# A change to a kernel

A Trainium2 kernel in Tile. Each change is traced through the code before it is run; then its result is given, and at the end why.

## The inputs

From the reference program:

~~~python
D_MODEL = 1024
BATCH = 1
SEQ = 512
DEPTH = 1
CTX_LEN = 256
GRID_W = 64
EPS = 1e-6
HG_HEADS = 4
HG_DK = 128
HG_DV = 128
HG_KDIM = HG_HEADS * HG_DK
HG_WIDTH = HG_HEADS * HG_DV
CHUNK = 32
HY_WIDTH = 512
HY_SHORT = 3
HY_EMB = 33
HY_FILTER_HIDDEN = 64
HY_FILTER_SCALE = 0.05
HY_DECAY_TARGET = 1e-2
HY_FAST_PCT = 0.3
HY_SLOW_PCT = 1.5
SPLIT_POINTS = (HG_KDIM, 2 * HG_KDIM, 3 * HG_KDIM, 3 * HG_KDIM + HG_WIDTH,
                3 * HG_KDIM + 2 * HG_WIDTH, 3 * HG_KDIM + 2 * HG_WIDTH + 3 * HY_WIDTH)
IN_WIDTH = 3 * HG_KDIM + 2 * HG_WIDTH + 3 * HY_WIDTH + 2 * D_MODEL
N_GROUPS = 4
EXPERTS_PER_GROUP = 8
TOP_K = 2
D_EXPERT = 512
kernel_name = "hybrid_hgrn2_hyena_hmoe_dit_block"
F32 = jnp.float32
~~~

The reference program's inputs, by name, type and shape:

~~~text
x: float32 [1, 512, 1024]
c: float32 [1, 1024]
ctx: float32 [1, 256, 1024]
c_ctx: float32 [1024]
ada_w: float32 [1, 1024, 6144]
ada_b: float32 [1, 6144]
norm1_g: float32 [1, 1024]
norm2_g: float32 [1, 1024]
w_in: float32 [1, 1024, 6144]
hgrn_lb: float32 [2, 2, 512]
hgrn_norm_g: float32 [1, 128]
hy_conv_w: float32 [1, 3, 1536]
hy_conv_b: float32 [1, 1536]
hy_filt_w1: float32 [1, 33, 64]
hy_filt_b1: float32 [1, 64]
hy_filt_freq1: float32 [1, 64]
hy_filt_w2: float32 [1, 64, 64]
hy_filt_b2: float32 [1, 64]
hy_filt_freq2: float32 [1, 64]
hy_filt_w3: float32 [1, 64, 1024]
hy_d: float32 [1, 512]
w_proj_a: float32 [1, 512, 1024]
w_proj_b: float32 [1, 512, 1024]
w_out: float32 [1, 1024, 1024]
moe_router_g_w: float32 [1, 1024, 4]
moe_router_g_b: float32 [1, 4]
moe_router_e_w: float32 [1, 4, 1024, 8]
moe_router_e_b: float32 [1, 4, 8]
moe_w_gate: float32 [1, 4, 8, 1024, 512]
moe_w_up: float32 [1, 4, 8, 1024, 512]
moe_w_down: float32 [1, 4, 8, 512, 1024]
final_norm_g: float32 [1024]
~~~

## The kernel

This version passes the check below. Parts that the changes do not touch are left out, as marked.

~~~python
import math
from contextlib import ExitStack
import concourse.bass as bass
import concourse.tile as tile
from concourse import mybir
from concourse.bass import ds
from concourse._compat import with_exitstack
F32 = mybir.dt.float32
F32R = mybir.dt.float32r
BF = mybir.dt.bfloat16
I32 = mybir.dt.int32
AF = mybir.ActivationFunctionType
OP = mybir.AluOpType
AX = mybir.AxisListType
P = 128
T = 512
NT = 4
TC = 256
D = 1024
KD = 8
H = 4
EPS = 1e-6
NE = 32
CAP = 64
NEXTRA = 15
NA = 19
NB = 23
NJ = 14
NU = 3
N8 = 10
FIX = 4
# ... lines 32 to 34 left out
PRIO = 150
LEAD = 2
BIG = 16
LAG = 4
NV = 5
TWO_PI_HI = 6.28125
TWO_PI_LO = 2.0 * math.pi - 6.28125
MAGIC = 12582912.0
C_ID, C_MF, C_MD, C_ONE, C_TRI, C_TOK, C_I8, C_I32, C_HALF, C_N = 0, 128, 256, 288, 416, 544, 548, 556, 588, 590
@with_exitstack
def kernel_body(ctx: ExitStack, tc: tile.TileContext, a, out, dbg=None):
    nc = tc.nc
    V, G = nc.vector, nc.gpsimd
    dbg = dbg or {}
    PSUM = bass.MemoryType.PSUM
    NOSYNC = mybir.DependencyInfo(mybir.DependencyClass.NoSync, mybir.DependencyReason.DATA)
    def dump(name, tile_ap, idx=None):
        if name in dbg:
            dst = dbg[name] if idx is None else dbg[name][idx]
            nc.sync.dma_start(dst, tile_ap)
    const = ctx.enter_context(tc.tile_pool(name="const", bufs=1))
    dram = ctx.enter_context(tc.tile_pool(name="dram", bufs=1, space=bass.MemoryType.DRAM))
    pp = ctx.enter_context(tc.tile_pool(name="pp", bufs=1, space=PSUM))
    base = ctx.enter_context(tc.tile_pool(name="base", bufs=1))
    mid = ctx.enter_context(tc.tile_pool(name="mid", bufs=1))
    front = ExitStack()
    fp = front.enter_context(tc.tile_pool(name="front", bufs=1))
    def ps_mm(shape=(P, 512)):
        return pp.tile(list(shape), F32, name="ps_mm", tag="mm", bufs=4)
    def ps_t(shape=(P, 512)):
        return pp.tile(list(shape), F32, name="ps_t", tag="t", bufs=4)
    def th(name, shape=(P, 512), dt=F32):
        return fp.tile(list(shape), dt, name=name, tag="h", bufs=NB)
    def tj(name, shape=(P, 512), dt=F32):
        return fp.tile(list(shape), dt, name=name, tag="j", bufs=NJ)
    def ts(name, shape=(P, 512), dt=F32):
        return fp.tile(list(shape), dt, name=name, tag="s", bufs=3)
    def ta(name, shape=(P, 2, 512), dt=F32):
        return mid.tile(list(shape), dt, name=name, tag="a", bufs=NA)
    def unit(name, shape, dt=F32):
        return base.tile(list(shape), dt, name=name, tag="w8", bufs=NU)
    gate, users = [None], []
    def act(o, i, f, **kw):
        r = nc.scalar.activation(o, i, f, **kw)
        if f not in (AF.Copy, AF.Identity, AF.Square):
            users.append(r)
            if gate[0] is not None:
                tc.add_manual_dep(r.ins, gate[0].ins.name, NOSYNC, reason="activation table")
        return r
    def act_set(name):
        p = nc.scalar.preload_act_table_set(name)
        for r in users:
            tc.add_manual_dep(p.ins, r.ins.name, NOSYNC, reason="activation table")
        users.clear()
        gate[0] = p
    EXPLN, SIGM, SILU = "natural_log_exp_and_others", "sigmoid_and_others", "silu_and_others"
    def mm(o, l, r, start=True, stop=True):
        nc.tensor.matmul(o, l, r, start=start, stop=stop)
    def mm3(o, l, r, start, stop):
        mm(o, l[1], r[0], start, False)
        mm(o, l[0], r[1], False, False)
        mm(o, l[0], r[0], False, stop)
    def split(view, shape):
        hi = fp.tile(list(shape), F32R, name="wh", tag="wh", bufs=2)
        lo = fp.tile(list(shape), F32R, name="wl", tag="wl", bufs=2)
        act(hi, view, AF.Copy)
        V.tensor_sub(lo, view, hi)
        return hi, lo
    def later(r):
        return tc.keep_in_program_order(r)
    cst = const.tile([P, C_N], F32, name="cst")
# ... lines 106 to 110 left out
    cT = const.tile([P, 2, KD], F32, name="cT")
# ... lines 112 to 120 left out
    eps_t = const.tile([P, 1], F32, name="eps_t")
# ... lines 122 to 138 left out
    zero = const.tile([P, 512], BF, name="zero")
    V.memset(zero, 0.0)
    def warm(n):
        p = ps_t()
        for i in range(n):
            mm(p, zero[:, 0:P], zero)
    V.tensor_copy(fw[0:33, 0, 64:P], fw[0:33, 0, 0:64])
    V.tensor_copy(fw[0:64, 1, 64:P], fw[0:64, 1, 0:64])
    pf = const.tile([P, 4], F32, name="pf")
    prm = const.tile([P, P], F32, name="prm")
    def cw(w, n):
        return prm[:, w * 12 + n:w * 12 + n + 1]
    def cb(n):
        return prm[:, 36 + n:37 + n]
    def hyd(n):
        return prm[:, 48 + n:49 + n]
    ng = prm[:, 68:69]
    xs_d = dram.tile([T, D], F32, name="xs_d")
    mrow_d = dram.tile([4, D], F32, name="mrow_d")
    ada_v = a["ada_w"][0].rearrange("(p k) n -> p k n", k=KD)
    w_in_v = a["w_in"][0].rearrange("(k p) n -> p k n", p=P)
    def columns2(c0, c1):
        w = unit("wi", (P, 2, KD, P))
        nc.sync.dma_start(w[:, 0], w_in_v[:, :, c0:c0 + P])
        nc.sync.dma_start(w[:, 1], w_in_v[:, :, c1:c1 + P])
        return w[:, 0], w[:, 1]
    def columns(c0):
        w = unit("wi", (P, KD, 256))
        nc.sync.dma_start(w, w_in_v[:, :, c0:c0 + 256])
        return w[:, :, 0:P], w[:, :, P:2 * P]
    xts = []
# ... lines 170 to 188 left out
    def ada_row(k):
        for j in range(4):
            mm(pada[32 * j:32 * j + 32], ccs[:, k, :], aws[k][:, j * 512:(j + 1) * 512], k == 0, k == KD - 1)
# ... lines 192 to 200 left out
    ccs = const.tile([P, KD, 32], F32, name="ccs")
# ... lines 202 to 205 left out
    def sin_layer(ps, b, f, nm):
        x = tj(nm + "a")
        V.tensor_scalar(x, ps, pf[:, b:b + 1], pf[:, f:f + 1], op0=OP.add, op1=OP.mult)
        n = tj(nm + "n")
        V.tensor_scalar(n, x, 1.0 / (2.0 * math.pi), MAGIC, op0=OP.mult, op1=OP.add)
        V.tensor_scalar(n, n, MAGIC, None, op0=OP.subtract)
        V.scalar_tensor_tensor(x, n, -TWO_PI_HI, x, op0=OP.mult, op1=OP.add)
        V.scalar_tensor_tensor(x, n, -TWO_PI_LO, x, op0=OP.mult, op1=OP.add)
        V.tensor_scalar(x, x, 3.1415925, -3.1415925, op0=OP.min, op1=OP.max)
        s = tj(nm + "s")
        act(s, x, AF.Sin)
        return s
# ... lines 218 to 228 left out
    def rstd_of(x, nm, junk, n=D):
        ss = const.tile([P, 1], F32, name=nm + "s", tag="st", bufs=8)
        act(junk, x, AF.Square, accum_out=ss)
        act(ss, ss, AF.Ln, scale=1.0 / n, bias=eps_t)
        r = const.tile([P, 1], F32, name=nm + "r", tag="st", bufs=8)
        act(r, ss, AF.Exp, scale=-0.5)
        return r
    hp, hm, xn = [], [], []
    def filters(m):
        for j, (dst, nm) in enumerate(((hp, "hp"), (hm, "hm"))):
            ph = ps_t()
            mm(ph, h2f[:, m * P:(m + 1) * P], w3[:, j])
            x = tj(f"{nm}{m}")
            V.tensor_mul(x, ph, dec[m])
            dst.append(x)
    def normed(i):
        r = rstd_of(xts[i], "x", th("junk", (P, D), BF))
        xn.append(ta("xn", (P, D)))
        V.tensor_scalar(xn[i], xts[i], r, None, op0=OP.mult)
    def dft_steps(b, srcs_c, srcs_s, new, r, hold=False):
        for cs, src in ((0, srcs_c), (2, srcs_s)):
            p2 = []
            for par in range(2):
# ... lines 252 to 255 left out
                if par == 0:
                    yield
            if hold and cs:
                yield
            o = th("dto")
            act(o, p2[1], AF.Copy)
# ... lines 262 to 267 left out
            r += [x, y]
            yield
    def dft(b, srcs_c, srcs_s, new):
        r = []
        for _ in dft_steps(b, srcs_c, srcs_s, new, r):
            pass
        return r
    def new_a():
        t = ta("spec")
        return t[:, 0], t[:, 1]
# ... lines 278 to 305 left out
    VLO = (0, 2, 4, 6)
    def turned(k, pool):
        p = pool()
        for i in range(NT):
            nc.tensor.transpose(p[:, i * P:(i + 1) * P], xn[i][:, k * P:(k + 1) * P], ident)
        return p
# ... lines 312 to 320 left out
    gc = const.tile([P, 2, KD], F32, name="gc")
    sc = const.tile([P, 2, KD], F32, name="sc")
    def by_k(x):
        return x.rearrange("p (j k) -> p k j", k=4)
    def shift_scale(j):
        V.tensor_add(by_k(sc[:, j]), pc[:, :, 0, :, j], by_k(prm[:, 81:89]))
        V.tensor_add(by_k(gc[:, j]), pc[:, :, 1, :, j], by_k(prm[:, 89:97]))
        V.scalar_tensor_tensor(gc[:, j], gc[:, j], 1.0, prm[:, 73:81], op0=OP.add, op1=OP.mult)
# ... lines 329 to 332 left out
    ws = [[fp.tile([P, KD, P], F32R, name=n, tag=n, bufs=2) for n in ("wh", "wl")] for w in firsts]
    pair = [ps_mm() for w in ws]
    def high(j):
        act(ws[j][0], firsts[j], AF.Copy)
    def low(j, eng):
        eng.tensor_sub(ws[j][1], firsts[j], ws[j][0])
    def partial(j, k):
        hi, lo = ws[j]
        mm3(pair[j], (hi[:, k], lo[:, k]), (hT[k][:, 0], hT[k][:, 1]), k == 0, k == KD - 1)
    raw = []
    def ready(k):
        if k + 5 < KD:
            pre.append(turned(k + 5, (ps_t, ps_mm, ps_t)[k]))
        raw.append(ts("hraw"))
        g, s = gc[:, 0, k:k + 1], sc[:, 0, k:k + 1]
        V.tensor_scalar(raw[k], pre[k], g, s, op0=OP.mult, op1=OP.add)
        hT.append(ta("hT", dt=F32R))
        act(hT[k][:, 0], pre[k], AF.Identity, scale=g, bias=s)
    def rest(k):
        (V if k in VLO else G).tensor_sub(hT[k][:, 1], raw[k], hT[k][:, 0])
# ... lines 353 to 372 left out
    def parts_of(w):
        return split(w, (P, KD, P))
    def times_x(w):
        p = ps_mm()
        for k in range(KD):
            mm3(p, (w[0][:, k], w[1][:, k]), (hT[k][:, 0], hT[k][:, 1]), k == 0, k == KD - 1)
        return p
    def times_ctx(w):
        q = ps_mm((P, TC))
        for k in range(KD):
            mm3(q, (w[0][:, k], w[1][:, k]), (hcT[k // 2][:, k % 2, 0], hcT[k // 2][:, k % 2, 1]), k == 0, k == KD - 1)
        return q
    def proj(w):
        return times_x(parts_of(w))
    def conv3(u, p, n):
        act(u, p, AF.Identity, scale=cw(1, n), bias=cb(n))
        V.scalar_tensor_tensor(u[:, 1:T], p[:, 0:T - 1], cw(0, n), u[:, 1:T], op0=OP.mult, op1=OP.add)
        V.scalar_tensor_tensor(u[:, 0:T - 1], p[:, 1:T], cw(2, n), u[:, 0:T - 1], op0=OP.mult, op1=OP.add)
    hcT = []
    def norm_ctx():
        cts = []
        for i in range(2):
# ... lines 395 to 398 left out
            cts.append(x)
        yield
        for kk in range(KD // 2):
            p = ps_t((P, 2, TC))
# ... lines 403 to 413 left out
            hcT.append(t)
            yield
    def weights():
        for j in range(1, 4):
            yield from columns2(2560 + P * j, 3072 + P * j)
        for j in range(0, 4, 2):
            yield from columns(3584 + P * j)
        yield from columns2(512, 1024)
    ut2 = [ta("u") for j in range(2)]
    u = [ut2[j // 2][:, j % 2] for j in range(4)]
# ... lines 424 to 426 left out
    def evac(n, p):
        if n < 8:
            j = n // 2
            if n % 2 == 0:
                conv3(u[j], p, j)
            else:
                x1 = tj("x1")
                conv3(x1, p, 4 + j)
                G.tensor_mul(u[j], u[j], x1)
        else:
            conv3(x0[n - 8], p, n)
# ... lines 438 to 442 left out
    def advance(n):
        nonlocal last
        p = times_x(seq.pop(0))
        seq.append(parts_of(next(wsrc)))
        evac(n - 1, last)
        last = p
# ... lines 449 to 467 left out
    Y = []
    def product(b, r):
# ... lines 470 to 472 left out
        for re, s, kr, ks in ((re0, s0, kr0, ks0), (re1, s1, kr1, ks1)):
# ... lines 474 to 481 left out
            pr.append((yr, re))
            yield
        (yr0, ys0), (yr1, ys1) = pr
        A, B, C, Dd = (th(f"Y{n}{b}") for n in range(4))
# ... lines 486 to 489 left out
        Y.append((A, B, C, Dd))
        yield
    def new_j():
        return tj("dx"), tj("dy")
# ... lines 494 to 514 left out
    Z, ZC, VB, VC, Q, S = {}, {}, {}, {}, {}, {}
    def gate_of(h, d, w):
        p, q = times_x(w), times_ctx(w)
        if d == 0:
            ZC[h] = tj("zc", (P, 2, TC))
        Z[d, h] = tj("z")
        act(Z[d, h], p, AF.Copy)
        V.tensor_copy(ZC[h][:, d], q)
# ... lines 523 to 544 left out
    lbc = const.tile([P, 3, 8], F32, name="lbc")
    mx = const.tile([P, 8], F32, name="lbm")
    V.tensor_max(mx, prm[:, 52:60], prm[:, 60:68])
    e01 = const.tile([P, 2, 8], F32, name="lbe")
# ... lines 549 to 555 left out
    def lb(d, h):
        return lbc[:, 0, d * 4 + h:d * 4 + h + 1]
    def oml(d, h):
        return lbc[:, 1, d * 4 + h:d * 4 + h + 1]
    smask = fp.tile([P, T + 32], F32, name="smask")
# ... lines 561 to 602 left out
    at = fp.tile([P, 4, P], F32, name="at")
    atd = fp.tile([P, 4, 32], F32, name="atd")
# ... lines 605 to 618 left out
        act(r, r, AF.Exp)
        V.scalar_tensor_tensor(r, ZC[h][:, d], oml(d, h), r, op0=OP.mult, op1=OP.mult)
        p = ps_t((P, TC))
        for b in range(2):
            nc.tensor.transpose(p[:, b * P:(b + 1) * P], r[:, b * P:(b + 1) * P], ident)
        kt = th("ckt", (P, TC))
        act(kt, p, AF.Copy)
        s = S2[h][:, d]
        S[d, h] = s
        p = ps_t((P, P))
        for b in range(2):
            mm(p, kt[:, b * P:(b + 1) * P], VC[h][:, b], b == 0, b == 1)
        V.tensor_copy(s[:, 0 if d == 0 else 3, :], p)
    def r4(x):
        return x.rearrange("p (b l c) -> p b l c", l=4, c=32)
    def r16(x):
        return x.rearrange("p (j c) -> p j c", c=32)
    def gla(d, h, lf):
        kk, q = Z[d, h], Q[h]
        c = th("c")
        if d == 0:
            V.tensor_tensor_scan(c, smask[:, 0:T], lf, 0.0, op0=OP.mult, op1=OP.add)
            mid, end = 16, 31
        else:
            V.tensor_tensor_scan(c[:, ::-1], smask[:, 1:T + 1][:, ::-1], lf[:, ::-1], 0.0, op0=OP.mult, op1=OP.add)
            mid, end = 15, 0
        c16 = r16(c)
        Qp = th("Qp")
        V.tensor_sub(r16(Qp), c16, c16[:, :, mid:mid + 1].to_broadcast([P, 16, 32]))
        Ke = th("Ke")
        V.tensor_sub(r16(Ke), c16[:, :, end:end + 1].to_broadcast([P, 16, 32]), c16)
        E = const.tile([P, 4, 4], F32, name="E", tag="E", bufs=2)
        act(E, c[:, end::32].rearrange("p (b l) -> p b l", l=4), AF.Exp)
        Kp = th("Kp")
        act(Kp, Qp, AF.Exp, scale=-1.0)
        act(Qp, Qp, AF.Exp)
        act(Ke, Ke, AF.Exp)
        Qe = c
        act(Qe, c, AF.Exp)
        V.tensor_mul(Qp, Qp, q)
        V.scalar_tensor_tensor(Kp, kk, oml(d, h), Kp, op0=OP.mult, op1=OP.mult)
        V.tensor_mul(Qe, Qe, q)
        V.scalar_tensor_tensor(Ke, kk, oml(d, h), Ke, op0=OP.mult, op1=OP.mult)
        F = const.tile([P, 4, 16], F32, name="F", tag="F", bufs=2)
        G.memset(F, 1.0)
        G.tensor_copy(F[:, :, 1], E[:, :, 0])
        G.tensor_mul(F[:, :, 2], E[:, :, 0], E[:, :, 1])
        G.tensor_mul(F[:, :, 3], F[:, :, 2], E[:, :, 2])
        G.tensor_copy(F[:, :, 6], E[:, :, 3])
        G.tensor_mul(F[:, :, 5], E[:, :, 2], E[:, :, 3])
        G.tensor_mul(F[:, :, 4], F[:, :, 5], E[:, :, 1])
        G.tensor_mul(F[:, :, 8], F[:, :, 2], F[:, :, 5])
        e1, e2 = E[:, :, 1], E[:, :, 2]
        if d == 0:
            G.tensor_copy(F[:, :, 10], e1)
            G.tensor_mul(F[:, :, 11], e1, e2)
            G.tensor_copy(F[:, :, 13], e2)
            up, dn = F[:, :, 0:4], F[:, :, 4:8]
        else:
            G.tensor_mul(F[:, :, 9], e1, e2)
            G.tensor_copy(F[:, :, 10], e2)
            G.tensor_copy(F[:, :, 12], e1)
            up, dn = F[:, :, 4:8], F[:, :, 0:4]
        fa, fb = F[:, :, 9:12], F[:, :, 12:14]
        KU = th("KU")
        G.tensor_mul(r4(KU), r4(Ke), dn[:, :, :, None].to_broadcast([P, 4, 4, 32]))
        Za = th("Za")[:, 0:384].rearrange("p (b l c) -> p b l c", l=3, c=32)
        sa = slice(1, 4) if d == 0 else slice(0, 3)
        G.tensor_mul(Za, r4(Qe)[:, :, sa], fa[:, :, :, None].to_broadcast([P, 4, 3, 32]))
        Zb = th("Zb")[:, 0:256].rearrange("p (b l c) -> p b l c", l=2, c=32)
        sb = slice(2, 4) if d == 0 else slice(0, 2)
        G.tensor_mul(Zb, r4(Qe)[:, :, sb], fb[:, :, :, None].to_broadcast([P, 4, 2, 32]))
        Zi = th("Zi")
        G.tensor_mul(r4(Zi), r4(Qe), up[:, :, :, None].to_broadcast([P, 4, 4, 32]))
        bs = (0, 1, 2) if d == 0 else (3, 2, 1)
        pk = ps_t((P, 3, P))
        for n, b in enumerate(bs):
            nc.tensor.transpose(pk[:, n], KU[:, b * P:(b + 1) * P], ident)
        kut = th("kut")[:, 0:384].rearrange("p (b c) -> p b c", c=P)
        act(kut, pk, AF.Copy)
        pu = ps_t((P, 3, P))
        for n, b in enumerate(bs):
            mm(pu[:, n], kut[:, n], VB[h][:, b])
        s = S[d, h]
        for n, b in enumerate(bs):
            nb = b + 1 if d == 0 else b - 1
            V.scalar_tensor_tensor(s[:, nb], s[:, b], F[:, b, 8:9], pu[:, n], op0=OP.mult, op1=OP.add)
        ps = ps_t((P, 4, P))
        for b in range(4):
            for i in range(4):
                k = slice(b * P + 32 * i, b * P + 32 * i + 32)
                o = ps[32 * i:32 * i + 32, b]
                if d == 0:
                    mm(o[:, 32 * i:32 * i + 32], Kp[:, k], Qp[:, k])
                    if i == 0:
                        mm(o[:, 32:128], Ke[:, k], Za[:, b])
                    elif i == 1:
                        mm(o[:, 64:128], Ke[:, k], Zb[:, b])
                    elif i == 2:
                        mm(o[:, 96:128], Ke[:, k], Qe[:, b * P + 96:b * P + 128])
                else:
                    mm(o[:, 96:128], Kp[:, k], Qp[:, k])
                    if i == 3:
                        mm(o[:, 0:96], Ke[:, k], Za[:, b])
                    elif i == 2:
                        mm(o[:, 0:64], Ke[:, k], Zb[:, b])
                    elif i == 1:
                        mm(o[:, 0:32], Ke[:, k], Qe[:, b * P:b * P + 32])
        if d == 1:
            V.tensor_mul(atd, ps[:, :, 96:128], maskd[:, None, :].to_broadcast([P, 4, 32]))
        for i in range(4):
            pr = slice(32 * i, 32 * i + 32)
            if d == 0:
                V.tensor_mul(at[pr, :, 32 * i:], ps[pr, :, 32 * i:],
                             maskf[pr, 32 * i:][:, None, :].to_broadcast([32, 4, P - 32 * i]))
            else:
                if i > 0:
                    V.tensor_copy(at[pr, :, 0:32 * i], ps[pr, :, 0:32 * i])
                x = at[pr, :, 32 * i:32 * i + 32]
                V.tensor_add(x, x, atd[pr])
        return Zi
    def core(h, sgc, sg):
        for d in range(2):
            ctx_state(d, h, sgc[:, d])
        zf = gla(0, h, sg[0])
        zb = gla(1, h, sg[1])
        po = ps_t()
        for b in range(4):
            o = po[:, b * P:(b + 1) * P]
            v = VB[h][:, b]
            mm(o, v, at[:, b], True, False)
            mm(o, S[0, h][:, b], zf[:, b * P:(b + 1) * P], False, False)
            mm(o, S[1, h][:, b], zb[:, b * P:(b + 1) * P], False, True)
        ot = th("ot")
        V.tensor_scalar(ot, po, ng, None, op0=OP.mult)
        sq = th("sq")
        act(sq, po, AF.Square)
        pm = ps_t()
        mm(pm, ones_m, sq)
        V.tensor_copy(sq, pm)
        return ot, sq
    def readout(ot, sq):
        act(sq, sq, AF.Ln, bias=eps_t)
        act(sq, sq, AF.Exp, scale=-0.5)
        V.tensor_mul(ot, ot, sq)
        return ot
    O = {}
    late = None
    proj_head(0)
    for h in range(4):
        r = sig_head(h)
        if late is not None:
            O[h - 1] = readout(*late)
        late = core(h, *r)
        if h < 3:
            proj_head(h + 1)
    wp_v = [a[n][0].rearrange("(k p) n -> p k n", p=P) for n in ("w_proj_a", "w_proj_b")]
    def branch_cols(j, c0):
        w = unit("wp", (P, 4, 512))
        nc.sync.dma_start(w, wp_v[j][:, :, c0:c0 + 512])
        return [w[:, :, i * P:(i + 1) * P] for i in range(4)]
    def times_y(w, y):
        p = ps_mm()
        for k in range(4):
            mm3(p, (w[0][:, k], w[1][:, k]), y[k], k == 0, k == 3)
        return p
    ada = dict(n=0)
    def ada_step():
        half, k = divmod(ada["n"], KD)
        ada["n"] += 1
        c0 = 2048 + 2048 * half
        if k == 0:
            ada["acc"] = [th("acc") for j in range(4)]
        for j in range(4):
            w, acc = th("ada"), ada["acc"][j]
            nc.sync.dma_start(w, ada_v[:, k, c0 + j * 512:c0 + (j + 1) * 512])
            if k == 0:
                V.tensor_scalar(acc, w, ccs[:, k, 0:1], None, op0=OP.mult)
            else:
                V.scalar_tensor_tensor(acc, w, ccs[:, k, 0:1], acc, op0=OP.mult, op1=OP.add)
    def ada_end():
        if ada["n"] % KD or "acc" not in ada:
            return
        acc, half = ada.pop("acc"), ada["n"] // KD - 1
        c0 = 2048 + 2048 * half
        brow = th("brow")
        G.memset(brow, 0.0)
        nc.scalar.dma_start(brow[0:128:32], a["ada_b"][0, c0:c0 + 2048].rearrange("(j n) -> j n", n=512))
        p = ps_t()
        for j in range(4):
            mm(p[32 * j:32 * j + 32], ones_m[:, 0:32], acc[j])
        mr = th("mr")
        V.scalar_tensor_tensor(mr, p, float(P), brow, op0=OP.mult, op1=OP.add)
        nc.scalar.dma_start(mrow_d.rearrange("m (j n) -> (m j) n", n=512)[4 * half:4 * half + 4], mr[0:128:32])
    gr = []
    for c in range(2):
        for w in columns(2048 + 256 * c):
            x = tj("g")
            act(x, proj(w), AF.Copy)
            gr.append(x)
            ada_step()
    def gates():
        for j, c0 in ((1, 5120), (0, 4096)):
            for n in range(8):
                if n % 2 == 0:
                    wg = columns(c0 + n * P)
                if n % 4 == 0:
                    wb = branch_cols(j, n * P)
                yield split(wg[n % 2], (P, KD, P))
                yield split(wb[n % 4], (P, 4, P))
    O[3] = readout(*late)
    act_set(SIGM)
    order.enter_context(tc.manual_schedule(engines={mybir.EngineType.PE, mybir.EngineType.DVE}))
    gsrc = gates()
    seq = [next(gsrc), next(gsrc)]
    def advance(f, y=None):
        p = f(seq.pop(0)) if y is None else f(seq.pop(0), y)
        seq.extend(w for w in [next(gsrc, None)] if w is not None)
        return p
    ya, gb = [], []
    for n in range(8):
        x, e = tj("gb"), tj("gs")
        act(e, advance(times_x), AF.Sigmoid)
        ada_end()
        p = advance(times_y, yb)
        V.tensor_mul(x, p, e)
        gb.append(x)
        ada_step()
        if n < 4:
            s = th("sgg")
            act(s, gr[n], AF.Sigmoid)
            G.tensor_mul(s, s, gr[n])
            V.tensor_mul(s, s, O[n])
            dump("y_a", s, n)
            hl = ta("ya", dt=F32R)
            act(hl[:, 0], s, AF.Copy)
            G.tensor_sub(hl[:, 1], s, hl[:, 0])
            ya.append((hl[:, 0], hl[:, 1]))
    w_out_v = a["w_out"][0].rearrange("(k p) d -> p k d", p=P)
    def out_raw(kk, hf):
        w = unit("wo", (P, 4, 512))
        nc.sync.dma_start(w, w_out_v[:, 4 * kk:4 * kk + 4, hf * 512:(hf + 1) * 512])
        return w
    def halves(hi, lo, w):
        act(hi, w, AF.Copy)
        V.tensor_sub(lo, w, hi)
        return hi, lo
    def row(m, tile_):
        nc.gpsimd.dma_start(tile_, mrow_d[m:m + 1, :].to_broadcast([P, D]))
    mix, wo0, es = [], [], []
    def mixed(n):
        hl = ta("mix", dt=F32R)
        act(hl[:, 0], es[n], AF.Copy)
        V.tensor_sub(hl[:, 1], es[n], hl[:, 0])
        mix.append((hl[:, 0], hl[:, 1]))
    for n in range(8):
        e = tj("ga")
        act(e, advance(times_x), AF.Sigmoid)
        ada_end()
        p = advance(times_y, ya)
        V.tensor_mul(e, e, p)
        G.tensor_add(e, e, gb[n])
        dump("mixed", e, n)
        es.append(e)
        if n < 4:
            ada_step()
        if n > 0:
            mixed(n - 1)
        if n in (3, 5):
            w = out_raw(n // 4, 0)
            for k in range(4):
                wo0.append(halves(th("woh", dt=F32R), th("wol", dt=F32R), w[:, k]))
    mixed(7)
    order.close()
    act_set(EXPLN)
    xacc = []
    for i in range(NT):
        x = ta("xacc", (P, D))
        nc.scalar.dma_start(x, xs_d[i * P:(i + 1) * P, :])
        xacc.append(x)
    gt1 = fp.tile([P, D], F32, name="gt1", tag="wh", bufs=2)
    row(0, gt1)
    raw1 = [out_raw(kk, 1) for kk in range(2)]
    wr = ts("wr", (P, KD, 36))
    later(nc.scalar.dma_start(wr[:, :, 0:4], a["moe_router_g_w"][0].rearrange("(k p) g -> p k g", p=P)))
    for g in range(4):
        later(nc.scalar.dma_start(wr[:, :, 4 + 8 * g:12 + 8 * g], a["moe_router_e_w"][0, g].rearrange("(k p) e -> p k e", p=P)))
    c0 = const.tile([P, 36], F32, name="c0")
    later(nc.scalar.dma_start(c0[:, 0:4], a["moe_router_g_b"].to_broadcast([P, 4])))
    later(nc.scalar.dma_start(c0[:, 4:36], a["moe_router_e_b"].rearrange("o g e -> o (g e)").to_broadcast([P, 32])))
    L = const.tile([P, NT, 36], F32, name="L")
    ss = const.tile([P, 2, NT], F32, name="ss")
    def add_x(i, hf, p):
        xs = xacc[i][:, hf * 512:(hf + 1) * 512]
        V.tensor_add(xs, xs, p)
        act(p, xs, AF.Square, accum_out=ss[:, hf, i:i + 1])
    def out_proj(i, hf, wo):
        p = ps_mm()
        for n in range(KD):
            k = (n + 6 * hf) % KD
            mm3(p, tuple(m[:, i * P:(i + 1) * P] for m in mix[k]), wo[k], n == 0, n == KD - 1)
            if n < KD - 1:
                yield
        if hf == 0:
            t = tj("wt")
            V.tensor_mul(t, p, gt1[:, 0:512])
            p = t
        xs = xacc[i][:, hf * 512:(hf + 1) * 512]
        V.tensor_add(xs, xs, p)
        act(p, xs, AF.Square, accum_out=ss[:, hf, i:i + 1])
        yield
    def steps(g, n=KD):
        for i in range(n):
            next(g)
    def router(i, hf):
        p = ps_t((P, 4, P))
        for j in range(4):
            nc.tensor.transpose(p[:, j], xacc[i][:, hf * 512 + j * P:hf * 512 + (j + 1) * P], ident)
        xT = ts("xT", (P, 4, P))
        if i % 2:
            V.tensor_copy(xT, p)
        else:
            act(xT, p, AF.Copy)
        p = ps_t((P, 36))
        for j in range(4):
            mm(p, xT[:, j], wr[:, 4 * hf + j], j == 0, j == 3)
        if hf == 0:
            V.tensor_copy(L[:, i], p)
        else:
            V.tensor_add(L[:, i], L[:, i], p)
    def modulation():
        mrk = th("mrk", (P, P))
        nc.gpsimd.dma_start(mrk[0:16], mrow_d[1:3].rearrange("m (k p) -> (m k) p", p=P))
        later(nc.gpsimd.dma_start(mrk[16:24], a["norm2_g"][0].rearrange("(k p) -> k p", p=P)))
        mk = const.tile([P, 3, KD], F32, name="mk")
        p = ps_t((P, 24))
        nc.tensor.transpose(p, mrk[0:24], ident[0:24, 0:24])
        V.tensor_copy(mk.rearrange("p m k -> p (m k)"), p)
        V.scalar_tensor_tensor(mk[:, 1], mk[:, 1], 1.0, mk[:, 2], op0=OP.add, op1=OP.mult)
        mp = const.tile([P, 3, KD], F32, name="mp")
        nc.gpsimd.dma_start(mp[:, 0:2], mrow_d[1:3].rearrange("m (p k) -> p m k", k=KD))
        later(nc.gpsimd.dma_start(mp[:, 2], a["norm2_g"][0].rearrange("(p k) -> p k", k=KD)))
        G.tensor_mul(mp[:, 1], mp[:, 1], mp[:, 2])
        G.tensor_add(mp[:, 1], mp[:, 1], mp[:, 2])
        s2w = ta("s2w", (P, KD, P))
        V.tensor_copy(s2w, mk[:, 0][:, :, None].to_broadcast([P, KD, P]))
        p = ps_t((P, 36))
        for k in range(KD):
            mm(p, s2w[:, k], wr[:, k], k == 0, k == KD - 1)
        V.tensor_add(c0, c0, p)
        V.tensor_tensor(wr, wr, mk[:, 1][:, :, None].to_broadcast([P, KD, 36]), op=OP.mult)
        return mk, mp
    mk, mp = modulation()
    wo1 = []
    for i in range(NT):
        steps(out_proj(i, 0, wo0))
        for k in range(2 * i, 2 * i + 2):
            if k < 6:
                hl = tj("woh", dt=F32R), tj("wol", dt=F32R)
            else:
                hl = fp.tile([P, 2, 512], F32R, name="wo", tag=("wh", "wl")[k - 6], bufs=2)
                hl = hl[:, 0], hl[:, 1]
            w = raw1[k // 4][:, k % 4]
            G.tensor_mul(w, w, gt1[:, 512:1024])
            wo1.append(halves(*hl, w))
        if i > 0:
            router(i - 1, 0)
    V.tensor_scalar(ss[:, 0], ss[:, 0], 1.0 / D, EPS, op0=OP.mult, op1=OP.add)
    wsrc = [a["moe_w_gate"][0].rearrange("g j (p k) f -> (g j) p k f", k=8),
            a["moe_w_up"][0].rearrange("g j (p k) f -> (g j) p k f", k=8),
            a["moe_w_down"][0].rearrange("g j (p k) d -> (g j) p k d", k=4)]
    def fetch_a(u, e, half):
        w = [ta("ew", (P, 2, 512)) for i in range(2)]
        for i in range(2):
            nc.sync.dma_start(w[i], wsrc[u][e][:, 4 * half + 2 * i:4 * half + 2 * i + 2])
        return [w[i // 2][:, i % 2] for i in range(4)]
    hh2 = []
    def finish(i):
        router(i, 1)
        r = const.tile([P, 1], F32, name="r2", tag="st", bufs=8)
        act(r, ss[:, 1, i:i + 1], AF.Ln, scale=1.0 / D, bias=ss[:, 0, i:i + 1])
        act(r, r, AF.Exp, scale=-0.5)
        V.scalar_tensor_tensor(L[:, i], L[:, i], r, c0, op0=OP.mult, op1=OP.add)
        dump("x_new", xacc[i], i)
        hi, lo = ta("h2h", (P, D), F32R), ta("h2l", (P, D), F32R)
        act(hi, xacc[i], AF.Copy, scale=r)
        if i < NT - 1:
            V.scalar_tensor_tensor(lo, xacc[i], r, hi, op0=OP.mult, op1=OP.subtract)
        else:
            t = ta("h2", (P, D))
            act(t, xacc[i], AF.Copy, scale=r)
            G.tensor_sub(lo, t, hi)
        hh2.append((hi, lo))
    router(NT - 1, 0)
    early = [fetch_a(1, e, 1) for e in range(2)]
    g = [out_proj(i, 1, wo1) for i in range(NT)]
    steps(g[0])
    steps(g[1], 4)
    finish(0)
    steps(g[1], 4)
    steps(g[2], LEAD)
    for n in range(KD - LEAD):
        steps(g[2], 1)
        steps(g[3], 1)
        if n == 1:
            finish(1)
    steps(g[3], LEAD - 1)
    finish(2)
    steps(g[3], 1)
    finish(3)
    dump("L", L)
    front.close()
    stream = ctx.enter_context(tc.tile_pool(name="stream", bufs=1, reuse_waits="tile"))
    post = ctx.enter_context(tc.tile_pool(name="post", bufs=1, reuse_waits="tile"))
    def pt_(name, shape, tag=None, bufs=1, dt=F32):
        return post.tile(list(shape), dt, name=name, tag=tag or name, bufs=bufs)
    def unit2(name, shape, n):
        if n < NV:
            return stream.tile(list(shape), F32, name=name, tag="va", bufs=NV)
        return post.tile(list(shape), F32, name=name, tag="vb", bufs=N8 - NV)
    gt2 = ta("gt2", (P, D))
    row(3, gt2)
    i8 = cst[:, C_I8:C_I8 + 8]
    i32 = cst[:, C_I32:C_I32 + 32]
    def rt(name, shape, dt=F32):
        return pt_(name, [P] + list(shape), dt=dt)
    tri_b = rt("tri_b", (P,), BF)
    V.tensor_copy(tri_b, cst[:, C_TRI:C_TRI + P])
    one_b = rt("one_b", (P,), BF)
    V.memset(one_b, 1.0)
    iota = rt("iota", (T,))
    G.iota(iota, pattern=[[1, T]], base=1, channel_multiplier=0, allow_small_or_imprecise_dtypes=True)
    def one_hot(pl, n):
        oh = pt_("oh", (P, NT, 4, CAP), "oh", 1, F32R)
        V.tensor_tensor(oh[:, :, 0:n], iota[:, None, None, 0:CAP].to_broadcast([P, NT, n, CAP]),
                        pl[:, :, :, None].to_broadcast([P, NT, n, CAP]), op=OP.is_equal)
        return oh
    def first_max(x, n, nm):
        m = rt(nm + "m", (NT,))
        V.tensor_reduce(m, x, axis=AX.X, op=OP.max)
        v = rt(nm + "v", (NT, n))
        V.tensor_tensor(v, x, m[:, :, None].to_broadcast([P, NT, n]), op=OP.is_ge)
        V.scalar_tensor_tensor(v, v, -8.0, i8[:, None, 0:n].to_broadcast([P, NT, n]), op0=OP.mult, op1=OP.add)
        mi = rt(nm + "i", (NT,))
        V.tensor_reduce(mi, v, axis=AX.X, op=OP.min)
        oh = rt(nm + "o", (NT, n))
        V.tensor_tensor(oh, v, mi[:, :, None].to_broadcast([P, NT, n]), op=OP.is_equal)
        return oh, m
    ohg, gm = first_max(L[:, :, 0:4], 4, "rg")
    le = L[:, :, 4:36].rearrange("p t (g e) -> p t g e", g=4)
    prod = pt_("prod", [P, NT, 4, 8], "r32", 2)
    V.tensor_tensor(prod, le, ohg[:, :, :, None].to_broadcast([P, NT, 4, 8]), op=OP.mult)
    el = rt("el", (NT, 8))
    V.tensor_reduce(el, prod.rearrange("p t g e -> p t e g"), axis=AX.X, op=OP.add)
    oh1, m1 = first_max(el, 8, "r1")
    el2 = rt("el2", (NT, 8))
    V.scalar_tensor_tensor(el2, oh1, -1e30, el, op0=OP.mult, op1=OP.add)
    oh2, m2 = first_max(el2, 8, "r2")
    A2 = rt("A2", (NT, 4, 8), BF)
    A1 = rt("A1", (NT, 4, 8), BF)
    A = rt("A", (NT + 1, NE), BF)
    V.memset(A[:, NT], 0.0)
    ohgb = ohg[:, :, :, None].to_broadcast([P, NT, 4, 8])
    V.tensor_tensor(A1, ohgb, oh1[:, :, None, :].to_broadcast([P, NT, 4, 8]), op=OP.mult)
    V.tensor_tensor(A2, ohgb, oh2[:, :, None, :].to_broadcast([P, NT, 4, 8]), op=OP.mult)
    A1f, A2f = (x.rearrange("p t g e -> p t (g e)") for x in (A1, A2))
    V.tensor_add(A[:, 0:NT], A1f, A2f)
    pq = ps_t((P, NT + 1, NE))
    mm(pq, tri_b, A, True, False)
    for i in range(NT):
# ... lines 1089 to 1100 left out
    W = rt("W", (2, NT))
# ... lines 1102 to 1117 left out
    def expert(s):
        if s < FIX:
            return s
        if s not in swap:
            swap[s] = nc.values_load(ids[0:1, s:s + 1], engines=[mybir.EngineType.SP], min_val=0, max_val=NE - 1)
        return swap[s]
    def fetch(u, e, half):
        k = 4 if u < 2 else 2
        n = ring[0] % (NU + N8)
        ring[0] += 1
        w = unit("ew", (P, k, 2048 // k)) if n < NU else unit2("ew", (P, k, 2048 // k), n - NU)
        ks = slice(k * half, k * half + k)
        if isinstance(e, int):
            nc.sync.dma_start(w, wsrc[u][e][:, ks])
        else:
            nc.sync.dma_start(w, wsrc[u][ds(e, 1)].rearrange("o p k f -> (o p) k f")[:, ks])
        return [w[:, i] for i in range(k)]
    def load2(u, j):
        r = [[], []]
        for half in range(2):
            for hh in range(2):
                r[hh] += early[hh] if u == 1 and half == 1 and j == 0 else fetch(u, expert(2 * j + hh), half)
        return r
    def slot_info(oh, sel, auxs):
        p = ps_t((P, 2))
        for hh in range(2):
            for i in range(NT):
                mm(p[64 * hh:64 * hh + 64], oh[:, i, sel[hh]].bitcast(F32), auxs[hh][:, i, :], i == 0, i == NT - 1)
        si = pt_("si", (P, 4), "si", 4)
        V.tensor_copy(si[:, 0:2], p)
        return si
    def spread(si, half=None):
        o = pt_("ohw", (P, T), "ohw", 2, F32R)
        if half is None:
            V.tensor_scalar(o, iota, si[:, 0:1], None, op0=OP.is_equal)
        else:
            V.tensor_scalar(o, iota, si[:, 0:1], half, op0=OP.is_equal, op1=OP.mult)
        return o
# ... lines 1156 to 1172 left out
    def infos(oh, q):
        return [slot_info(oh, (2 * m, 2 * m + 1), [aux[:, :, 4 * q + 2 * m + hh] for hh in range(2)])
                for m in range(2)]
    def prepare(q):
        oh = one_hot(place[:, :, 4 * q:4 * q + 4], 4)
        xg = [ta("xg", (P, KD, P)) for m in range(2)]
        gather(oh, 4, xg, (0, KD))
        return list(zip(xg, infos(oh, q)))
# ... lines 1181 to 1198 left out
    def turn(hd):
        p = ps_t((P, 4, P))
        for k in range(4):
            nc.tensor.transpose(p[:, k], hd[:, k::4], ident)
        hT = pt_("hT", (P, 4, P), "hT", 1)
        act(hT, p, AF.Copy)
        return hT
    def parts(yf, n):
        yh, yl = ta("yh", dt=F32R), ta("yl", dt=F32R)
        for hf in range(n):
            act(yh[:, hf], yf[:, hf], AF.Copy)
            G.tensor_sub(yl[:, hf], yf[:, hf], yh[:, hf])
        return yh, yl
    def down(j, hT, si, he=None, sie=None):
        w = load2(2, j)
        py = [ps_mm() for hf in range(2)]
# ... lines 1215 to 1227 left out
    def add(i, hf, ow, yh, yl):
        p = ps_t()
        mm(p, ow[:, i * P:(i + 1) * P], yl, True, False)
        mm(p, ow[:, i * P:(i + 1) * P], yh, False, True)
        xs = xacc[i][:, hf * 512:(hf + 1) * 512]
        V.tensor_add(xs, xs, p)
    def spread(si, half=None):
        o = pt_("ohw", (P, T), "ohw", 2, F32R)
        if half is None:
            V.tensor_scalar(o, iota, si[:, 0:1], None, op0=OP.is_equal)
        else:
            V.tensor_scalar(o, iota, si[:, 0:1], half, op0=OP.is_equal, op1=OP.mult)
        return o
    def add_back(si, yh, yl):
        ow = spread(si)
        for i in range(NT):
            for hf in range(2):
                add(i, hf, ow, yh[:, hf], yl[:, hf])
    def one_gather(pl, au):
        oh = one_hot(pl, 1)
        xe = ta("xe", (P, KD, P))
        gather(oh, 1, [xe], (0, KD))
        return xe, slot_info(oh, (0, 0), [au, au])
    def one_mm(xe, w):
        p = ps_mm((P, P, 2))
        for k in range(KD):
            for hh in range(2):
                mm(p[64 * hh:64 * hh + 64], xe[:, k, 0:CAP],
                   w[k].rearrange("p (c k) -> p c k", k=4)[:, :, 2 * hh:2 * hh + 2], k == 0, k == KD - 1)
        return p
    def one_hidden(ge):
        t = ta("he").rearrange("p a b -> p (a b)")
        hd, hT = t[:, 0:256].rearrange("p (c k) -> p c k", k=2), t[:, 256:512].rearrange("p (k a b) -> p k a b", k=2, a=2)
        act(hd, ge[0], AF.Silu)
        V.tensor_mul(hd, hd, ge[1])
        p = ps_t((P, 2, 2, CAP))
        for k in range(2):
            nc.tensor.transpose(p[:, k], hd[:, :, k], ident)
        act(hT, p, AF.Copy)
        return hT
    def one_down(hT, w, si):
        py = ps_mm()
        for k in range(4):
            for hf in range(2):
                mm(py[64 * hf:64 * hf + 64], hT[:, k % 2, k // 2], w[k][:, hf * 512:(hf + 1) * 512], k == 0, k == 3)
        yf = ta("y")
        for hf in range(2):
            r = slice(64 * hf, 64 * hf + 64)
            V.scalar_tensor_tensor(yf[r, 0], py[r], si[r, 1:2], gt2[r, hf * 512:(hf + 1) * 512],
                                   op0=OP.mult, op1=OP.mult)
        return parts(yf, 1)
    def one_add(si, yh, yl):
        for hf in range(2):
            ow = spread(si, cst[:, C_HALF + hf:C_HALF + hf + 1])
            for i in range(NT):
                add(i, hf, ow, yh[:, 0], yl[:, 0])
# ... lines 1284 to 1321 left out
    def exchange(x, n, nm):
        sb, nb = (sel[:, m][:, None, :].to_broadcast([P, n, NE]) for m in range(2))
        t = pt_("t", (P, NT, NE), "r32", 2)[:, 0:n]
        v = rt(nm, (n, 2))
        V.tensor_tensor(t, x, sb, op=OP.mult)
        V.tensor_reduce(v[:, :, 0], t, axis=AX.X, op=OP.add)
        V.tensor_copy(v[:, :, 1], x[:, :, BIG])
        V.tensor_tensor(t, sb, v[:, :, 1:2].to_broadcast([P, n, NE]), op=OP.mult)
        V.tensor_tensor(x, x, nb, op=OP.mult)
        V.tensor_tensor(x, x, t, op=OP.add)
        V.tensor_copy(x[:, :, BIG], v[:, :, 0])
# ... lines 1333 to 1349 left out
    JB = BIG // 2
    xg, si = ready.pop(0)
    y, be, bs = None, None, None
# ... lines 1353 to 1389 left out
_INS = ['x', 'c', 'ctx', 'c_ctx', 'ada_w', 'ada_b', 'norm1_g', 'norm2_g', 'w_in', 'hgrn_lb', 'hgrn_norm_g',
# ... lines 1391 to 1412 left out
    def emb(n):
        g = (np.arange(n, dtype=f)[:, None] * om[None, :]).astype(np.float64)
        return np.concatenate([np.sin(g), np.cos(g)], axis=1).astype(f)
# ... lines 1416 to 1441 left out
def build(nc, inputs, dbg_shapes=None):
    import numpy as _np
    arrays, aps = {}, {}
    for name in _INS:
        arrays[f"in_{name}_dram"] = _np.ascontiguousarray(inputs[name])
    for name, v in constants().items():
        arrays[f"in_{name}_dram"] = v
    for key, v in arrays.items():
        aps[key[3:-5]] = nc.dram_tensor(key, v.shape, mybir.dt.from_np(v.dtype), kind="ExternalInput").ap()
    out = nc.dram_tensor("out_0_dram", (1, T, D), F32, kind="ExternalOutput").ap()
    dbg = {k: nc.dram_tensor(f"dbg_{k}", s, F32, kind="ExternalOutput").ap() for k, s in (dbg_shapes or {}).items()}
    with tile.TileContext(nc) as tc:
        kernel_body(tc, aps, out, dbg)
    return arrays
def kernel(**inputs):
    import concourse.bacc as _bacc
    from concourse.bass_utils import run_bass_kernel_spmd as _run
    nc = _bacc.Bacc("TRN2", target_bir_lowering=False, num_devices=1)
    arrays = build(nc, inputs)
    r = _run(nc, [arrays], core_ids=[0])
    return r.results[0]["out_0_dram"]
~~~

## The check

Each version is built for the chip and then run in the instruction-level simulator with its race detector on. The run must end, and the outputs must be finite and agree with the reference within bounds. A version can fail by a data race, a semaphore race, a deadlock, NaN or inf, wrong values, a read of memory that it has not written, or a refusal by the build. The simulator fills memory that was never written with NaN and refuses most reads of bytes that still belong to an earlier tile. Tile gives a tile its slot at its first write; tiles of one tag take their slots in the order in which the code first writes them, while other ready work may be reordered; a deadlock over slots is found when the kernel is built. The race detector takes semaphore waits and drains, with what follows from them, as order. Queue order serves between TensorE's matmuls and transposes, except in the row-tile case below; on another engine it does not order a compute instruction's write after an earlier compute instruction's read, whatever the distance. It also counts as data races, when nothing orders them, two engines on one PSUM bank and 32-partition quadrant, reads included; two matmuls from different row tiles of one tiling mode into one bank and quadrant; and two Pool instructions in which different Q7 cores both read or both write the same 16 partitions, the cores being counted from each operand's start partition. A wait on an engine's compute instruction covers its earlier compute instructions. Most reads of SBUF or PSUM bytes last written under another tensor's name are refused, padding included.

## Change 1, to the kernel above

~~~diff
--- before.py
+++ after.py
@@ -816,16 +816,27 @@
             x = tj("g")
             act(x, proj(w), AF.Copy)
             gr.append(x)
-            ada_step()
+            if c == 1:
+                ada_step()
     def gates():
-        for j, c0 in ((1, 5120), (0, 4096)):
+        wg, wb = {}, {}
+        def gate_cols(j, n):
+            if j < 2:
+                wg[j, n] = columns((5120, 4096)[j] + n * P)
+        gate_cols(0, 0)
+        for j in range(2):
+            wb[j, 0] = branch_cols(1 - j, 0)
+            gate_cols(j, 2)
             for n in range(8):
-                if n % 2 == 0:
-                    wg = columns(c0 + n * P)
-                if n % 4 == 0:
-                    wb = branch_cols(j, n * P)
-                yield split(wg[n % 2], (P, KD, P))
-                yield split(wb[n % 4], (P, 4, P))
+                yield split(wg[j, n // 2 * 2][n % 2], (P, KD, P))
+                if n == 1:
+                    gate_cols(j, 4)
+                if n == 5:
+                    gate_cols(j + 1, 0)
+                yield split(wb[j, n // 4 * 4][n % 4], (P, 4, P))
+                if n == 3:
+                    wb[j, 4] = branch_cols(1 - j, 4 * P)
+                    gate_cols(j, 6)
     O[3] = readout(*late)
     act_set(SIGM)
     order.enter_context(tc.manual_schedule(engines={mybir.EngineType.PE, mybir.EngineType.DVE}))
@@ -839,11 +850,12 @@
     for n in range(8):
         x, e = tj("gb"), tj("gs")
         act(e, advance(times_x), AF.Sigmoid)
-        ada_end()
         p = advance(times_y, yb)
         V.tensor_mul(x, p, e)
         gb.append(x)
-        ada_step()
+        for i in range(1 if n < 2 else 2):
+            ada_step()
+            ada_end()
         if n < 4:
             s = th("sgg")
             act(s, gr[n], AF.Sigmoid)
@@ -874,14 +886,11 @@
     for n in range(8):
         e = tj("ga")
         act(e, advance(times_x), AF.Sigmoid)
-        ada_end()
         p = advance(times_y, ya)
         V.tensor_mul(e, e, p)
         G.tensor_add(e, e, gb[n])
         dump("mixed", e, n)
         es.append(e)
-        if n < 4:
-            ada_step()
         if n > 0:
             mixed(n - 1)
         if n in (3, 5):
~~~

### Trace

1. Hunks in order.
 - `gr` loop: `ada_step()` runs only for `c == 1`, so 2 calls there instead of 4. Tag `h` (`acc`, `ada`), DVE, SP DMA.
 - `gates()`: the units from `columns` and `branch_cols`, all tag `w8` with `NU = 3` slots, are requested ahead of use through dicts `wg`, `wb`. `j` now runs 0, 1.
 - First `n` loop: the leading `ada_end()` goes; one or two pairs of `ada_step(); ada_end()` per trip. Tag `h`, one PSUM tile of tag `t` per `ada_end`, `mrow_d`.
 - Second `n` loop: `ada_end()` and `if n < 4: ada_step()` go.

2. Does the ada count still make 16? `c == 1` gives 2 steps; n = 0, 1 give 1 each (4); n = 2 to 7 give 2 each, so 6, 8, 10, 12, 14, 16. `half, k = divmod(ada["n"], KD)` covers half 0 for counts 0 to 7 and half 1 for 8 to 15. `ada_end` acts only when `ada["n"] % KD` is 0 and `"acc"` is present: in trip 3 after its second step (8) and in trip 7 after its second step (16). At 8 the accs are popped before the next step sets new ones with `k == 0`. Both halves are complete and each is flushed once, `half = 8 // 8 - 1 = 0` and `16 // 8 - 1 = 1`. The values and the rows of `mrow_d` are unchanged.

3. Who reads `mrow_d`? `row(0, gt1)` and `modulation()` come after `order.close()`, later than trip 7. The last store is now earlier in the code than before, so the DRAM dependence keeps its direction. Closed.

4. Does the `ada_end` matmul group conflict with others? `p = ps_t()` is a tile of its own, tag `t`; the four outputs at partitions 0, 32, 64, 96 are different column tiles and different quadrants, as in the unchanged body. The operands `ones_m` and `acc[j]` are unchanged too. Closed.

5. Tag `h`, 23 slots: at most 4 `acc` live, and each step's four `ada` tiles are read once by DVE directly after their DMA. In trip 3 `brow` and `mr` come after the accs' last step and before the next accs. A trip 3 `sgg` follows, read in that trip. At 4 `acc`, 4 `ada`, `brow`, `mr` and `sgg`, these tiles need far fewer than 23 slots. The `woh`/`wol` tiles come in the second loop, where no acc exists any more. Closed as far as the printed lines go; h tiles carried in from earlier are not fully shown.

6. Are the indices of `gates()` right? Old: first pass `j = 1`, base 5120, `branch_cols(1, ...)`. New: `j = 0` takes `(5120, 4096)[0]` and `branch_cols(1 - 0, ...)`. Second pass: 4096 and `branch_cols(0, ...)`. `wg[j, n // 2 * 2]` has keys 0, 2, 4, 6; `wb[j, n // 4 * 4]` has 0, 4. `gate_cols(1, 0)` is issued at j = 0, n = 5; `gate_cols(2, 0)` at j = 1, n = 5 does nothing. Every key exists before its read. Widths 256 = 2 x 128 and 512 = 4 x 128 agree with `n % 2` and `n % 4`.

7. Slots of `w8` within the generator. Call the gate units A0, A2, A4, A6 and the branch units B0, B4.
 - Start: A0, B0, A2, three live.
 - After the second split of A0 (n = 1) A4 takes its slot: B0, A2, A4.
 - After n = 3's B0 split, both A2 and B0 are finished; B4 and A6 enter: A4, B4, A6.
 - After A4's second split (n = 5), the next pass's A0 enters: B4, A6, A0'.
 - After n = 7, B0' and A2' replace B4 and A6.
 The generator alone never needs a fourth slot held. But it now keeps all three slots full, where the old one kept two (one gate unit and one branch unit). Does anybody else ask for `w8` while it runs?

8. Yes: `out_raw` does `w = unit("wo", (P, 4, 512))`, called in the second loop at `if n in (3, 5)`. The generator's position there: `seq = [next(gsrc), next(gsrc)]` gives 2 items; the first loop makes 16 advances, 18 items; the second loop's trips 0 to 3 make 8 more, 26 items. Each pass yields 16, so the second pass has yielded its items 0 to 9; item 9 is the `wb` split of n = 4.
 - A4' was requested after item 2. Its first half is read by item 8; its second half by item 10 (n = 5), not yet produced.
 - B4' and A6' were requested after item 7. B4' still has items 11, 13, 15 to come; A6' items 12 and 14.
 So all three slots are held at `out_raw(0, 0)`, and the earliest to be released is A4', by item 10, which is produced by `advance(times_x)` of trip 4.

9. Can the DMA into `wo` merely wait for that? Its readers follow at once: `wo0.append(halves(th("woh", ...), th("wol", ...), w[:, k]))`, with `act(hi, w, AF.Copy)` and `V.tensor_sub(lo, w, hi)`. Item 10's split is `act(hi, view, AF.Copy)` and `V.tensor_sub(lo, view, hi)`, which reads A4' on DVE. The region is under `tc.manual_schedule(engines={mybir.EngineType.PE, mybir.EngineType.DVE})`, and `order.close()` comes only after `mixed(7)`. DVE therefore keeps code order: the four `wol` subtractions of trip 3 come before item 10's subtraction of trip 4.
 The cycle: `wol` subtraction waits for the `wo` DMA; the DMA waits for a `w8` slot; the slot waits for the last accessor of A4', the DVE subtraction of item 10; that stands behind the `wol` subtraction on DVE. The other two slots are released later still, by items 14 and 15, both behind the same DVE instruction.

10. Did the passing version escape this, and does the count agree? At 26 items the old generator held its gate unit of n = 4 and its branch unit of n = 4, so two; the third slot was free for `wo`. At n = 5 (30 items) it held the gate unit of n = 6 and the same branch unit, and the first `wo` was done. That agrees with `NU = 3`.

11. Could the scheduler dodge it? ACT is not under the manual order, so item 10's ACT copy may go early, but the release needs all accessors, the DVE one included. The left-out lines do not change a `w8` holder here: any further holder would only make it tighter.

12. Forecast. The ada moves, indices and DRAM order close. The one fault is the slot cycle at `out_raw(0, 0)` in trip 3 of the second loop, independent of timing, since it follows from code order on DVE and three slots. The build should report a deadlock over slots before any simulation.

Verdict before the run: it deadlocks (chance of passing: 4 in 100).

### Result

The version deadlocked.

~~~text
DeadlockException: Deadlock detected!
Tile wo_4016 (needed by I-4017, InstDMACopy from kernel.py::872) is waiting for a slot of tag 'w8' of pool 'base' (bufs=3); all of that tag's slots are held by wi_3845, wi_3987, wp_3985.
Tile wh_4113 (needed by I-4115, InstActivation from kernel.py::78) is waiting for a slot of tag 'wh' (without tag= or offset=, a tile's tag is its name) of pool 'front' (bufs=2); all of that tag's slots are held by wh_4060, wh_4078.
If the tiles on a line above must be live at the same time, raise bufs= for their tag or give some of them another tag.
  line 1469, in kernel: arrays = build(nc, inputs)
  line 1462, in build: with tile.TileContext(nc) as tc:
~~~

## Trying a fix

Steps 8 and 9 found it: `wo_4016` wants a `w8` slot held by `wi_3845` (A4'), `wp_3985` (B4') and `wi_3987` (A6'); the `wh` line only follows. In the second pass, `gate_cols(j, 6)` must wait until A4' is finished.

~~~diff
--- before.py
+++ after.py
@@ -833,9 +833,10 @@
                     gate_cols(j, 4)
                 if n == 5:
-                    gate_cols(j + 1, 0)
+                    gate_cols(1, 6 * j)
                 yield split(wb[j, n // 4 * 4][n % 4], (P, 4, P))
                 if n == 3:
                     wb[j, 4] = branch_cols(1 - j, 4 * P)
-                    gate_cols(j, 6)
+                    if j == 0:
+                        gate_cols(j, 6)
     O[3] = readout(*late)
     act_set(SIGM)
~~~

At trip 3, A4' and B4' hold two slots, so `wo` gets the third. A6' is requested after item 10, still before its use at item 12; at trip 5, A6' and B4' leave one slot for the second `wo`. Keys `wg[1, 0]` and `wg[1, 6]` exist before their reads. The first pass keeps its order. What remains is a fault behind the deadlock, perhaps in tag `h`, whose earlier holders are partly left out. Chance of passing: 88 in 100.

The patched version passed the check.

The pass bears out steps 8 and 9: with A6' requested by `gate_cols(1, 6 * j)` only after item 10, both `wo` units in the second loop find a slot. The doubt about tag `h` did not come true in the check; the patched version was not run on a chip. The patch cures the fault and gives up one earlier prefetch, that of A6', which still precedes its use.

## Why change 1 failed

The rule, from the build's message and the code: a request for a slot must not depend on a release by an instruction that stands, on an engine kept in code order, behind one that waits for the requested tile. Before the change, `gates()` held one gate unit and one branch unit at each `out_raw` call of the second loop, so the third slot of `NU = 3` was free.

On a chip. The build stops while the instructions are being ordered, so no program exists and nothing reaches a chip.

The trace in hindsight. Steps 8 and 9 decided it, and their counts hold. That DVE keeps code order under `manual_schedule` was inferred from the call; the deadlock supports it. A tile gets its slot at its first write, so `wh_4060` and `wh_4078`, numbered after `wo_4016`, show that ACT copies behind the `wo` request were placed, as step 11 allowed. Step 3 did not name `row(3, gt2)`, a third reader of `mrow_d`, which stands later still.

Step 5 left unseen holders of tag `h` open. The patched version keeps the ada changes of steps 2 to 5, so its pass settles that doubt for the check.

To carry over. When a generator starts prefetching into a shared tag, count the slots held at every other request for that tag, and check whether every instruction that could free one stands, on an engine kept in code order, behind a reader of the requested tile.
